# A change to a kernel

A Trainium2 kernel in Tile for eight cores. Each change is traced through the code before it is run; then its result is given, and at the end why.

## The inputs

From the reference program:

~~~python
D_MODEL = 2048
BATCH = 1
SEQ = 512
DEPTH = 1
CHUNK = 64
EPS = 1e-6
A_HEADS = 8
A_HEAD_DIM = 128
A_WIDTH = A_HEADS * A_HEAD_DIM
B_HEADS = 8
B_HEAD_DIM = 128
B_WIDTH = B_HEADS * B_HEAD_DIM
Q_RANK = 512
KV_RANK = 256
IDX_HEADS = 16
IDX_DIM = 128
TOPK_MAX = 256
Q_BLOCK = 128
REL_BUCKETS = 32
REL_MAX_DIST = 128
SPLIT_SIZES = (A_WIDTH, A_WIDTH, A_WIDTH, A_WIDTH,
               Q_RANK, KV_RANK, IDX_DIM, IDX_HEADS, B_WIDTH,
               D_MODEL, D_MODEL)
SPLIT_POINTS = tuple(sum(SPLIT_SIZES[:i + 1]) for i in range(len(SPLIT_SIZES) - 1))
IN_WIDTH = sum(SPLIT_SIZES)
kernel_name = 'hgrn2_dsa_gated_hybrid_block'
F32 = jnp.float32
_drawn_inputs = setup_float32
def setup_float32(seed: int = 0) -> dict:
    key = jax.random.key(0)
    ks = jax.random.split(key, 20)
    nrm = lambda k, shape, scale: jax.random.normal(k, shape, F32) * scale
    return {
        'x': nrm(ks[0], (BATCH, SEQ, D_MODEL), 1.0),
        'norm_w': 1.0 + nrm(ks[1], (DEPTH, D_MODEL), 0.02),
        'w_in': nrm(ks[2], (DEPTH, D_MODEL, IN_WIDTH), D_MODEL ** -0.5),
        'lb_table': nrm(ks[3], (DEPTH + 1, A_WIDTH), 0.1),
        'gnorm_a': 1.0 + nrm(ks[4], (DEPTH, A_HEAD_DIM), 0.02),
        'q_norm_w': 1.0 + nrm(ks[5], (DEPTH, Q_RANK), 0.02),
        'kv_norm_w': 1.0 + nrm(ks[6], (DEPTH, KV_RANK), 0.02),
        'w_uq': nrm(ks[7], (DEPTH, Q_RANK, B_WIDTH), Q_RANK ** -0.5),
        'w_qidx': nrm(ks[8], (DEPTH, Q_RANK, IDX_HEADS * IDX_DIM), Q_RANK ** -0.5),
        'w_ukv': nrm(ks[9], (DEPTH, KV_RANK, 2 * B_WIDTH), KV_RANK ** -0.5),
        'kidx_norm_w': 1.0 + nrm(ks[10], (DEPTH, IDX_DIM), 0.02),
        'kidx_norm_b': nrm(ks[11], (DEPTH, IDX_DIM), 0.02),
        'w_pa': nrm(ks[12], (DEPTH, A_WIDTH, D_MODEL), A_WIDTH ** -0.5),
        'w_pb': nrm(ks[13], (DEPTH, B_WIDTH, D_MODEL), B_WIDTH ** -0.5),
        'w_out': nrm(ks[14], (DEPTH, D_MODEL, D_MODEL), D_MODEL ** -0.5),
        'rel_bias': nrm(ks[15], (REL_BUCKETS, B_HEADS), 0.5),
        'final_norm_w': 1.0 + nrm(ks[16], (D_MODEL,), 0.02),
    }
def setup_float32(seed=0):
    import zlib
    import numpy as np
    out = dict(_drawn_inputs(seed))
    spreads = {}
    factors = {'norm_w': 4.827,
     'lb_table': 8.0,
     'gnorm_a': 8.0,
     'q_norm_w': 8.0,
     'kv_norm_w': 8.0,
     'kidx_norm_w': 8.0,
     'kidx_norm_b': 8.0,
     'rel_bias': 3.052,
     'final_norm_w': 2.902}
    for name, (base, spread) in spreads.items():
        noise = np.random.default_rng([zlib.crc32(name.encode()), seed]).standard_normal(out[name].shape)
        drawn = base * np.exp(spread * noise) if base else spread * noise
        out[name] = __import__('jax').numpy.asarray(drawn.astype(out[name].dtype))
    for name, factor in factors.items():
        out[name] = (out[name] * factor).astype(out[name].dtype)
    return out
def setup_inputs():
    return {k: jnp.asarray(v).astype(jnp.bfloat16) for k, v in setup_float32(0).items()}
~~~

## The kernel

This version passes the check below. Parts that the changes do not touch are left out, as marked.

~~~python
import math
import numpy as np
import ml_dtypes
from concourse import mybir, bass
from concourse.libnrt import PhysicalAddress, get_dma_mask_from_physical, logical_to_physical_core_id
F32 = mybir.dt.float32
F32R = mybir.dt.float32r
BF = mybir.dt.bfloat16
I32 = mybir.dt.int32
U16 = mybir.dt.uint16
ALU = mybir.AluOpType
ACT = mybir.ActivationFunctionType
AX = mybir.AxisListType
ALL8 = [list(range(8))]
NEG = -1.0e30
EPS = 1e-6
WIN = 3
HM_AFTER = 5
NE = 8
ARMS = 512
# ... lines 21 to 28 stand in the diff
def _buckets(rel):
    n = np.abs(rel)
    base = np.where(rel > 0, 16, 0)
    large = 8 + (np.log(np.maximum(n, 1).astype(np.float32) / np.float32(8)) / np.float32(math.log(128 / 8))
                 * np.float32(8)).astype(np.int32)
    large = np.minimum(large, 15)
    return base + np.where(n < 8, n, large)
def _consts():
# ... lines 37 to 48 left out
    for h in (64, 32, 16, 8, 4, 2, 1):
        masks.append((s // (2 * h) == t // (2 * h)) & (s % (2 * h) < h) & (t % (2 * h) >= h))
    masks.append(s == t)
# ... lines 52 to 61 left out
def kernel(tc, ins, outs):
# ... lines 63 to 65 left out
    d_cf = nc.inline_tensor(cf_np, name="c_cf")
    d_cb = nc.inline_tensor(cb_np, name="c_cb")
    d_onehot = nc.inline_tensor(onehot_np, name="c_onehot")
    d_pen = nc.inline_tensor(pen_np, name="c_pen")
    d_inv = nc.inline_tensor(inv_np, name="c_inv")
    d_mask = nc.inline_tensor(mask_np, name="c_mask")
    pid = nc.sync.partition_id()
    w_in = ins["w_in"]
    V, S, G, T = nc.vector, nc.scalar, nc.gpsimd, nc.tensor
# ... lines 75 to 81 stand in the diff
            tc.manual_schedule():
        pool_tag = {id(pm): "m", id(pt): "t", id(pb): "b"}
        def W(shape, nm):
            return wp.tile(shape, BF, name=nm, tag="w")
        def bank(pool, nm, dt=F32, shape=(128, 512)):
            return pool.tile(list(shape), dt, name=nm, tag=pool_tag[id(pool)])
        kall = sb.tile([128, 8, 128], BF, name="kall")
        ckall = sb.tile([128, 8, 128], F32R, name="ckall")
# ... lines 90 to 96 stand in the diff
        yaall = yy[:, 0]
        yball = yy[:, 1]
        big = []
        def load(o, i, eng=None, throttle=True):
            d = (eng or nc.sync).dma_start(out=o, in_=i)
            if throttle:
                if len(big) >= WIN:
# ... lines 104 to 136 stand in the diff
        sdiv = cst.tile([64, 3], F32, name="sdiv")
        V.memset(sdiv[:, 0:1], 1.0 / 512)
        V.memset(sdiv[:, 1:2], 1.0 / 256)
        V.memset(sdiv[:, 2:3], 1.0 / 128)
        one1 = cst.tile([128, 1], F32, name="one1")
        V.memset(one1[:], 1.0)
        L = {}
        def load_main(off, nm):
            t = W([128, 16, 128], nm)
            load(t[:], w_in[0, :, bass.ds(pid * 128 + off, 128)].rearrange("(k p) f -> p k f", p=128))
            L[nm] = t
        def load_m(off, nm):
            L[nm] = []
            for hf in range(2):
                t = W([128, 8, 256], f"{nm}{hf}")
                load(t[:], w_in[0, 1024 * hf:1024 * (hf + 1), bass.ds(pid * 256 + off, 256)].rearrange("(k p) f -> p k f", p=128))
# ... lines 153 to 164 stand in the diff
            load_main(1024, "w_f")
            load_main(0, "w_q")
            pen2 = cst.tile([128, 256], F32, name="pen2")
            inv = cst.tile([128, 512], BF, name="inv")
            for hf in range(2):
                nc.sync.dma_start(out=pen2[64 * hf:64 * hf + 64, :], in_=d_pen[bass.ds(pid, 1), 256 * hf:256 * hf + 256].to_broadcast([64, 256]))
            nc.sync.dma_start(out=inv[:], in_=d_inv[bass.ds(pid, 1), :].to_broadcast([128, 512]))
            L["pen2"], L["inv"] = pen2, inv
            oneh = cst.tile([32, 576], BF, name="oneh")
            nc.sync.dma_start(out=oneh[:], in_=d_onehot[bass.ds(pid, 1), :, :].rearrange("o b u -> (o b) u"))
            rb = cst.tile([32, 8], BF, name="rb")
            nc.sync.dma_start(out=rb[:], in_=ins["rel_bias"][:, :])
            L["oneh"], L["rb"] = oneh, rb
            load_main(2048, "w_i")
            masks = cst.tile([128, 8, 128], U16, name="masks")
# ... lines 180 to 182 left out
            for k in range(2):
                t = cst.tile([128, 2048], BF, name=f"wukv{k}")
                load(t[:], ins["w_ukv"][0, 128 * k:128 * (k + 1), :])
                L["wukv"].append(t)
            L["wuq"] = []
            for k in range(2):
                t = W([128, 2, 1024], f"wuq{k}")
                load(t[:], ins["w_uq"][0, 256 * k:256 * (k + 1), :].rearrange("(k p) f -> p k f", p=128))
                L["wuq"].append(t)
# ... lines 192 to 210 stand in the diff
                cc.wait_inc(cc.sems[i], inc, acquire=[dst])
            xT = pt.tile([128, 16, 64], BF, name="xT", tag="t")
            xw = sb.tile([128, 16, 64], F32, name="xw", tag="T4a")
            HL = sb.tile([128, 16, 2, 64], BF, name="HL", tag="T4b")
            sq = sb.tile([64, 2048], BF, name="sq", tag="T4e")
            ms = sb.tile([64, 2], F32, name="ms")
# ... lines 217 to 222 stand in the diff
                V.tensor_tensor(out=xw[:, ks, :], in0=xT[:, ks, :], in1=nw[:, ks].unsqueeze(2).to_broadcast([128, 8, 64]), op=ALU.mult)
                S.copy(HL[:, ks, 0, :], xw[:, ks, :])
                V.tensor_tensor(out=HL[:, ks, 1, :], in0=xw[:, ks, :], in1=HL[:, ks, 0, :], op=ALU.subtract)
            S.activation(out=sq[:, 1024:2048], in_=x_tok[:, 1024:2048], func=ACT.Square, accum_out=ms[:, 1:2])
            mse = sb.tile([64, 1], F32, name="mse")
            V.tensor_tensor(out=mse[:], in0=ms[:, 0:1], in1=ms[:, 1:2], op=ALU.add)
# ... lines 229 to 242 stand in the diff
                l = HL[:, k, :, :]
                w = wc[k // 2]
                T.matmul(c1[:], l, w[:, k % 2, 0:512], start=(k == 0), stop=(k == 15))
                T.matmul(c2[:, 0:400], l, w[:, k % 2, 512:912], start=(k == 0), stop=(k == 15))
            for k in range(4):
                cmm(k)
            rsp = bank(pt, "rsp")
            T.matmul(rsp[:, 0:64], rsb[:], ident[0:64, 0:64], start=True, stop=True)
            rs_bc = sb.tile([128, 64], F32, name="rs_bc")
            V.tensor_copy(rs_bc[:], rsp[:, 0:64])
            hm = sb.tile([128, 16, 64], BF, name="hm", tag="T2a")
            h_op = V.tensor_tensor(out=hm[:], in0=xw[:], in1=rs_bc[:].unsqueeze(1).to_broadcast([128, 16, 64]), op=ALU.mult)
            tc.add_manual_dep(h_op.ins, wc_d[HM_AFTER].ins.name, mybir.DependencyInfo(mybir.DependencyClass.Sync, mybir.DependencyReason.DATA), reason="send order")
# ... lines 256 to 261 stand in the diff
                def step(i):
                    def go():
                        if i == 0:
                            st["ps"] = bank(pm, nm)
                        for k in range(16 * i // n, 16 * (i + 1) // n):
                            T.matmul(st["ps"][:], wget(k), hTv[:, :, k, :], start=(k == 0), stop=(k == 15))
                        if i == n - 1:
                            post(st["ps"])
# ... lines 270 to 276 stand in the diff
                            L[nm] = sb.tile([128, 2, 512], F32, name=nm, tag=dst)
# ... lines 278 to 284 stand in the diff
            scr = sb.tile([64, 512], F32, name="scr", tag="T2b")
            mu = sb.tile([64, 1], F32, name="mu")
            kc = sb.tile([64, 128], F32, name="kc")
            rstd = sb.tile([64, 3], F32, name="rstd")
# ... lines 289 to 294 left out
            def cnorm():
                S.copy(clo[:, 512:912], c2[64:128, 0:400])
                V.tensor_tensor(out=c_sb[:, 512:912], in0=c2[0:64, 0:400], in1=clo[:, 512:912], op=ALU.add)
                S.copy(clo[:, 0:512], c1[64:128, :])
                V.reduce_sum(out=mu[:], in_=c_sb[:, 768:896], axis=AX.X)
                V.tensor_scalar(out=mu[:], in0=mu[:], scalar1=1.0 / 128, scalar2=None, op0=ALU.mult)
                V.tensor_scalar(out=kc[:], in0=c_sb[:, 768:896], scalar1=mu[:], scalar2=None, op0=ALU.subtract)
                S.activation(out=scr[:, 0:256], in_=c_sb[:, 512:768], func=ACT.Square, accum_out=st3[:, 1:2])
                S.activation(out=scr[:, 0:128], in_=kc[:], func=ACT.Square, accum_out=st3[:, 2:3])
                V.tensor_tensor(out=c_sb[:, 0:512], in0=c1[0:64, :], in1=clo[:, 0:512], op=ALU.add)
                S.activation(out=scr[:], in_=c_sb[:, 0:512], func=ACT.Square, accum_out=st3[:, 0:1])
                V.scalar_tensor_tensor(out=st3[:, 1:3], in0=st3[:, 1:3], scalar=1.0, in1=sdiv[:, 1:3], op0=ALU.mult, op1=ALU.mult)
                V.tensor_scalar(out=st3[:, 1:3], in0=st3[:, 1:3], scalar1=em[:], scalar2=None, op0=ALU.add)
                rsqrt(rstd[:, 1:3], st3[:, 1:3], 64, 2)
                V.tensor_scalar(out=kc[:], in0=kc[:], scalar1=rstd[:, 2:3], scalar2=None, op0=ALU.mult)
                V.tensor_scalar(out=c_sb[:, 512:768], in0=c_sb[:, 512:768], scalar1=rstd[:, 1:2], scalar2=None, op0=ALU.mult)
# ... lines 311 to 317 stand in the diff
                T.transpose(tk[:, 128:192], c_sb[:, 640:768], ident[0:64, 0:64])
                V.tensor_scalar(out=k32[:], in0=tk[:, 0:64], scalar1=vf[:, 6:7], scalar2=vf[:, 7:8], op0=ALU.mult, op1=ALU.add)
# ... lines 320 to 325 stand in the diff
                V.tensor_tensor(out=cq32[:], in0=tq[:, 0:256].rearrange("p (a t) -> p a t", a=4), in1=vf[:, 0:4].unsqueeze(2).to_broadcast([128, 4, 64]), op=ALU.mult)
                V.tensor_copy(cqh[:, 0], cq32[:])
                V.tensor_tensor(out=cqh[:, 1], in0=cq32[:], in1=cqh[:, 0], op=ALU.subtract)
                V.tensor_tensor(out=ck[:], in0=tk[:, 64:192].rearrange("p (a t) -> p a t", a=2), in1=vf[:, 4:6].unsqueeze(2).to_broadcast([128, 2, 64]), op=ALU.mult)
                bcast(1, ckall[:], ck[:].rearrange("p a t -> p (a t)"))
                wiv = c_sb[:, 896:912].rearrange("p (i two) -> p i two", two=2)
# ... lines 332 to 339 stand in the diff
                        L["qi"] = sb.tile([128, 2, 16, 64], BF, name="qi", tag="T4e")
                    qi = L["qi"]
                    ps = bank(pb, f"qi{qd}")
                    for h in range(4):
                        n = 0
                        for k in range(4):
                            for a in range(2):
                                T.matmul(ps[:, 64 * h:64 * h + 64], L["wqi"][qd][:, k, 128 * h:128 * h + 128], cqh[:, a, k, :], start=(n == 0), stop=(n == 7))
                                n += 1
                    psv = ps[:, 0:256].rearrange("p (h t) -> p h t", h=4)
                    S.copy(qi[:, 0, 4 * qd:4 * qd + 4, :], psv)
                    V.tensor_tensor(out=qi[:, 1, 4 * qd:4 * qd + 4, :], in0=psv, in1=qi[:, 0, 4 * qd:4 * qd + 4, :], op=ALU.subtract)
                return go
            def score(i):
                def go():
                    qi = L["qi"]
                    ps = bank(pb, f"sc{i}")
                    for n, (a, b) in enumerate(((0, 0), (0, 1), (1, 0))):
                        T.matmul(ps[:], qi[:, a, 2 * i:2 * i + 2, :], kav[:, :, b, :], start=(n == 0), stop=(n == 2))
                    if i == 0:
                        L["acc"] = sb.tile([128, 512], F32, name="acc", tag="T2a")
                    acc = L["acc"]
                    if i == 0:
                        V.tensor_scalar(out=acc[:], in0=ps[:], scalar1=0.0, scalar2=wsel[:, i:i + 1], op0=ALU.max, op1=ALU.mult)
                    else:
                        rl = rot.tile([128, 512], F32, name="rl", tag="r2k", bufs=4)
# ... lines 366 to 375 stand in the diff
            oth = sb.tile([128, 128], F32, name="oth")
            thr = sb.tile([128, 1], F32, name="thr")
            selm = sb.tile([128, 512], BF, name="selm")
            def foldf():
                ps = bank(pb, "fold")
                T.matmul(ps[:], fold, L["acc"][:], start=True, stop=True)
                L["fold"] = ps
                V.tensor_tensor(out=sk[0:64, :], in0=ps[0:64, 0:256], in1=L["pen2"][0:64, :], op=ALU.add)
                V.tensor_tensor(out=sk[64:128, :], in0=ps[64:128, 256:512], in1=L["pen2"][64:128, :], op=ALU.add)
# ... lines 385 to 391 left out
            def thresh():
                S.copy(oth[0:64, :], m8[64:128, :])
                V.tensor_copy(oth[64:128, :], m8[0:64, :])
                rev = bass.AP(oth[:].tensor, oth[:].offset + 127, [list(oth[:].ap[0]), [-1, 128]])
                V.tensor_tensor(out=m8[:], in0=m8[:], in1=rev, op=ALU.max)
# ... lines 397 to 403 stand in the diff
            TE = TK + RD * 16
            at(TE, thresh)
            cum = sb.tile([128, 512], F32, name="cum")
            kA = sb.tile([128, 512], BF, name="kA")
# ... lines 408 to 412 left out
            def post_f(ps):
                sg = sb.tile([128, 512], F32, name="sg", tag="a2", bufs=2)
                S.activation(out=sg[:], in_=ps[:], func=ACT.Sigmoid)
                f = sb.tile([128, 512], F32, name="f", tag="a2", bufs=2)
                V.tensor_scalar(out=f[:], in0=sg[:], scalar1=lbd[:, 2:3], scalar2=lbd[:, 1:2], op0=ALU.mult, op1=ALU.add)
                V.tensor_scalar(out=kA[:], in0=f[:], scalar1=-1.0, scalar2=1.0, op0=ALU.mult, op1=ALU.add)
                lf = sb.tile([128, 512], F32, name="lf", tag="a2", bufs=2)
                S.activation(out=lf[:], in_=f[:], func=ACT.Ln)
                V.tensor_tensor_scan(out=cum[:], data0=one1[:].to_broadcast([128, 512]), data1=lf[:], initial=0.0, op0=ALU.mult, op1=ALU.add)
# ... lines 422 to 429 stand in the diff
                        L["vps"] = bank(pm, "m_i")
                    vps = L["vps"]
                    for k in range(16):
                        for a in range(2):
                            T.matmul(vps[64 * a:64 * a + 64, 128 * b:128 * b + 128], hTv[:, 2 * b + a, k, :], L["w_i"][:, k, :], start=(k == 0), stop=(k == 15))
                    if b == 3:
                        S.copy(vA[:], vps[:].rearrange("p (b f) -> p b f", b=4))
                return go
            for b in range(4):
                at(39.5 + 1.1 * b, val(b))
            def bias1():
                bv = sb.tile([8, 576], BF, name="bv")
                for a, (lo, n) in enumerate(((0, 512), (512, 64))):
                    bp = bank(pt, f"bp{a}")
# ... lines 444 to 457 stand in the diff
                for h in range(8):
                    n = 0
                    for k in range(4):
                        for a in range(2):
                            T.matmul(ps[:, 64 * h:64 * h + 64], L["wuq"][k // 2][:, k % 2, h * 128:(h + 1) * 128], cqh[:, a, k, :], start=(n == 0), stop=(n == 7))
                            n += 1
                psv = ps[:].rearrange("p (h t) -> p h t", h=8)
                S.copy(qt[:, 0], psv)
                V.tensor_tensor(out=qt[:, 1], in0=psv, in1=qt[:, 0], op=ALU.subtract)
                L["qt"] = qt
            at(42.2, qproj)
            def wkt(h2):
                def go():
                    if h2 == 0:
                        L["wkT"] = sb.tile([128, 8, 256], BF, name="wkT", tag="T4c")
                    wukv = L["wukv"]
                    tp = pt.tile([128, 4, 256], BF, name="tp", tag="t")
                    for hh in range(4):
                        h = 4 * h2 + hh
                        for c in range(2):
                            T.transpose(tp[:, hh, 128 * c:128 * c + 128], wukv[c][:, 256 * h:256 * h + 128], identb)
                    S.copy(L["wkT"][:, 4 * h2:4 * h2 + 4, :], tp[:])
                return go
            at(41.0, wkt(0))
# ... lines 482 to 541 left out
            def pcy(i):
                def go():
                    PT = L["PT"]
                    if i == 0:
                        L["pc"] = sb.tile([128, 2, 512], BF, name="pc", tag="T2a")
                        L["yo"] = bank(pm, "yo")
                    pc, yo = L["pc"], L["yo"]
                    ps = bank(pb, f"pc{i}")
                    cs = slice(128 * i, 128 * i + 128)
                    for c in range(2):
                        for b in range(4):
                            T.matmul(ps[:, 128 * c:128 * c + 128], ckt[:, b, 128 * c:128 * c + 128], PT[:, b, cs], start=(b == 0), stop=(b == 3))
                    S.copy(pc[:, :, cs], ps[:, 0:256].rearrange("p (c t) -> p c t", c=2))
                    for h in (2 * i, 2 * i + 1):
                        for c in range(2):
                            T.matmul(yo[:, 64 * h:64 * h + 64], L["wukv"][c][:, 256 * h + 128:256 * h + 256], pc[:, c, 64 * h:64 * h + 64], start=(c == 0), stop=(c == 1))
                return go
            TA = TE + 1.2
            for i in range(4):
                at(TA + 0.8 * i, mx_(i))
                at(TA + 1.5 + 0.8 * i, pt_(i))
                at(TA + 2.9 + 0.8 * i, pcy(i))
            def ybf():
                yb = sb.tile([128, 512], BF, name="yb")
                V.tensor_tensor(out=yb[:], in0=L["yo"][:], in1=bgT[:].rearrange("p r t -> p (r t)"), op=ALU.mult)
# ... lines 567 to 573 stand in the diff
                S.activation(out=ga[:], in_=ps[:], func=ACT.Silu)
                G.tensor_scalar(out=ga[:], in0=ga[:], scalar1=vf[:, 8:9], scalar2=None, op0=ALU.mult)
            def post_b(ps):
                S.activation(out=bg[:].rearrange("p r t -> p (r t)"), in_=ps[:], func=ACT.Silu)
                bcast(3, bgT[:], bg[:], "R p S f -> S p R f", a2a=True)
            m_gate((55.0, 60.0), "smb", "T4b", "w_mb")
            main_T(46.0, "m_g", lambda k: L["w_g"][:, k, :], post_g)
            main_T(50.3, "m_b", lambda k: L["w_b"][:, k, :], post_b)
            def lev_d(li, h):
                def go():
# ... lines 584 to 586 left out
                    D = rot.tile([128, nb, 2, h], F32, name="D", tag="r2k", bufs=4)
                    G.tensor_tensor(out=D[:, :, 0, :], in0=ref, in1=cv[:, :, 0, :], op=ALU.subtract)
                    G.tensor_tensor(out=D[:, :, 1, :], in0=cv[:, :, 1, :], in1=ref, op=ALU.subtract)
                    E = rot.tile([128, nb, 2, h], BF, name="E", tag="E", bufs=3)
                    S.activation(out=E[:].rearrange("p b two h -> p (b two h)"), in_=D[:].rearrange("p b two h -> p (b two h)"), func=ACT.Exp)
                    L[f"E{h}"] = E
                return go
            def lev_m(li, h):
                def go():
                    E = L[f"E{h}"]
                    Gt = rot.tile([128, 512], BF, name="Gt", tag="Gt", bufs=2)
# ... lines 598 to 635 left out
            def obr():
                ops = bank(pt, "ops")
                so = sb.tile([128, 4], F32, name="so")
                for b in range(4):
                    terms = [(Ad[:, b, :], b)]
                    if b == 1:
                        terms.append((A128[:, 0, :], 0))
                    if b == 3:
                        terms.append((A128[:, 1, :], 2))
                    if b >= 2:
                        terms += [(A256[:, s_, 128 * (b - 2):128 * (b - 1)], s_) for s_ in range(2)]
                    for n, (l, s_) in enumerate(terms):
                        T.matmul(ops[:, 128 * b:128 * b + 128], l, vA[:, s_, :], start=(n == 0), stop=(n == len(terms) - 1))
                for b in range(4):
                    sqo = rot.tile([128, 128], BF, name="sqo", tag="sqo")
                    S.activation(out=sqo[:], in_=ops[:, 128 * b:128 * b + 128], func=ACT.Square, accum_out=so[:, b:b + 1])
                V.tensor_scalar(out=so[:], in0=so[:], scalar1=1.0 / 128, scalar2=EPS * 128, op0=ALU.mult, op1=ALU.add)
                ro = sb.tile([128, 4], F32, name="ro")
                rsqrt(ro[:], so[:], 128, 4)
                on = sb.tile([128, 4, 128], BF, name="on")
                V.tensor_tensor(out=on[:], in0=ops[:].rearrange("p (b f) -> p b f", b=4), in1=ro[:].unsqueeze(2).to_broadcast([128, 4, 128]), op=ALU.mult)
                L["on"] = on
            def yaf():
                tp = pt.tile([128, 4, 128], BF, name="otp", tag="t")
                for b in range(4):
                    T.transpose(tp[:, b, :], L["on"][:, b, :], identb)
                ya = sb.tile([128, 512], BF, name="ya")
                V.tensor_tensor(out=ya[:], in0=tp[:].rearrange("p b f -> p (b f)"), in1=L["ga"][:], op=ALU.mult)
# ... lines 664 to 674 stand in the diff
            at(TY + 1, mtf)
            def paf(j):
                def go():
                    ps = bank(pm, "pa")
                    for k in range(8):
                        T.matmul(ps[:], L["w_pa"][:, k, 128 * j:128 * j + 128], yaall[:, k, :], start=(k == 0), stop=(k == 7))
                    t1 = rot.tile([128, 512], F32, name="t1", tag="r2k", bufs=4)
# ... lines 682 to 696 stand in the diff
            at(TP + 2.1, paf(1))
            at(TP + 4.2, pbf(0))
            at(TP + 6.3, pbf(1))
# ... lines 700 to 736 stand in the diff
~~~

## The check

Each version is built for the chip and then run in the instruction-level simulator with its race detector on. The run must end, and the outputs must be finite and agree with the reference within bounds. A version can fail by a data race, a semaphore race, a deadlock, NaN or inf, wrong values, a read of memory that it has not written, or a refusal by the build. The simulator fills memory that was never written with NaN and refuses most reads of bytes that still belong to an earlier tile. Tile gives a tile its slot at its first write; tiles of one tag take their slots in the order in which the code first writes them, while other ready work may be reordered; a deadlock over slots is found when the kernel is built.

## Change 1, to the kernel above

~~~diff
--- before.py
+++ after.py
@@ -21,8 +21,8 @@
 def input_shard_spec():
     ax = ("core_a", "core_b", "hbm")
     return {
-        "x": (None, ax, None),
-        "lb_table": (None, ax),
+        "w_out": (None, None, ax),
+        "final_norm_w": (ax,),
         "w_pa": (None, None, ax),
         "w_pb": (None, None, ax),
     }
@@ -75,7 +75,7 @@
     plan = []
     def at(t, fn):
         plan.append((t, len(plan), fn))
-    with tc.sbuf_pool(name="wp", bufs=16) as wp, tc.sbuf_pool(name="cst", bufs=1) as cst, \
+    with tc.sbuf_pool(name="wp", bufs=12) as wp, tc.sbuf_pool(name="cst", bufs=1) as cst, \
             tc.sbuf_pool(name="sb", bufs=1) as sb, tc.sbuf_pool(name="rot", bufs=2) as rot, \
             tc.psum_pool(name="pm", bufs=2) as pm, tc.psum_pool(name="pt", bufs=2) as pt, \
             tc.psum_pool(name="pb", bufs=4) as pb, tc.tile_pool(name="dr", bufs=1, space=bass.MemoryType.DRAM) as dr, \
@@ -90,7 +90,9 @@
         hT = sb.tile([128, 8, 1024], BF, name="hT", tag="H16")
         yy = sb.tile([128, 2, 8, 512], BF, name="yy")
         bgT = sb.tile([128, 8, 64], BF, name="bgT")
-        ma = sb.tile([128, 8, 128], BF, name="ma")
+        mah = [sb.tile([128, 8, 512], BF, name=f"ma{h}") for h in range(2)]
+        zsall = [sb.tile([128, 8, 2], F32, name=f"zsall{h}") for h in range(2)]
+        fa = sb.tile([128, 2, 2, 8, 256], BF, name="fa")
         hTv = hT[:].rearrange("p r (k t) -> p r k t", k=16)
         ckv = ckall[:].rearrange("p r (a t) -> p r a t", a=2)
         kav = kall[:].rearrange("p r (a t) -> p r a t", a=2)
@@ -104,33 +106,35 @@
                     tc.add_manual_dep(d.ins, big[-WIN].ins.name, mybir.DependencyInfo(mybir.DependencyClass.Sync, mybir.DependencyReason.DATA), reason="load order")
                 big.append(d)
             return d
-        x_tok = sb.tile([64, 2048], BF, name="x_tok")
+        x_tok = sb.tile([64, 2048], BF, name="x_tok", tag="T4d")
         identb3 = cst.tile([128, 3, 128], BF, name="identb3")
-        nc.scalar.dma_start(out=identb3[:], in_=d_cb[:, :].rearrange("p (a f) -> p a f", a=3))
+        vrow = cst.tile([32, 128], BF, name="vrow")
         identb = identb3[:, 0, :]
         flip = identb3[:, 1, :]
         negi = identb3[:, 2, :]
-        nw = cst.tile([128, 16], BF, name="nw")
         for hf in range(2):
-            nc.sync.dma_start(out=x_tok[:, 1024 * hf:1024 * hf + 1024], in_=ins["x"][0, :, 1024 * hf:1024 * hf + 1024])
-        with nc.allow_non_contiguous_dma("norm vectors"):
-            nc.scalar.dma_start(out=nw[:], in_=ins["norm_w"][0].rearrange("(k p) -> p k", p=128))
+            nc.sync.dma_start(out=x_tok[:, 1024 * hf:1024 * hf + 1024], in_=ins["x"][0, bass.ds(pid * 64, 64), 1024 * hf:1024 * hf + 1024])
+        nc.sync.dma_start(out=identb3[:], in_=d_cb[:, :].rearrange("p (a f) -> p a f", a=3))
+        VROWS = ((0, 16, ins["norm_w"][0]), (16, 4, ins["q_norm_w"][0]), (20, 2, ins["kv_norm_w"][0]), (22, 1, ins["kidx_norm_w"][0]),
+                 (23, 1, ins["kidx_norm_b"][0]), (24, 1, ins["gnorm_a"][0]), (25, 1, ins["lb_table"][0]), (26, 1, ins["lb_table"][1]))
+        for lo, n, src in VROWS[:1]:
+            nc.sync.dma_start(out=vrow[lo:lo + n, :], in_=src.rearrange("(k p) -> k p", p=128))
         wc = []
         wc_d = []
         for i in range(8):
             t = W([128, 2, 912], f"wc{i}")
             wc_d.append(load(t[:], w_in[0, 256 * i:256 * (i + 1), 4096:5008].rearrange("(k p) f -> p k f", p=128)))
             wc.append(t)
+            if i == 2:
+                for lo, n, src in VROWS[1:]:
+                    if lo >= 25:
+                        src = src[bass.ds(pid * 128, 128)]
+                    nc.sync.dma_start(out=vrow[lo:lo + n, :], in_=src.rearrange("(k p) -> k p", p=128))
         identf2 = cst.tile([128, 2, 128], F32, name="identf2")
-        nc.scalar.dma_start(out=identf2[:], in_=d_cf[:, :].rearrange("p (a f) -> p a f", a=2))
+        nc.sync.dma_start(out=identf2[:], in_=d_cf[:, :].rearrange("p (a f) -> p a f", a=2))
         ident = identf2[:, 0, :]
         fold = identf2[:, 1, :]
-        vecs = cst.tile([128, 11], BF, name="vecs")
-        with nc.allow_non_contiguous_dma("norm vectors"):
-            for lo, n, src in ((0, 4, ins["q_norm_w"][0]), (4, 2, ins["kv_norm_w"][0]), (6, 1, ins["kidx_norm_w"][0]),
-                               (7, 1, ins["kidx_norm_b"][0]), (8, 1, ins["gnorm_a"][0]),
-                               (9, 1, ins["lb_table"][0]), (10, 1, ins["lb_table"][1])):
-                nc.scalar.dma_start(out=vecs[:, lo:lo + n], in_=src.rearrange("(k p) -> p k", p=128))
+        nw = cst.tile([128, 16], F32, name="nw")
         vf = cst.tile([128, 11], F32, name="vf")
         nhalf = cst.tile([128, 4], F32, name="nhalf")
         V.memset(nhalf[:], -0.5)
@@ -153,12 +157,8 @@
                 L[nm].append(t)
         def loads2():
             L["wqi"] = []
-            for k in range(2):
-                t = W([128, 4, 512], f"wqi{k}")
-                load(t[:], ins["w_qidx"][0, :, 512 * k:512 * k + 512].rearrange("(k p) f -> p k f", p=128))
-                L["wqi"].append(t)
             load_m(6032, "w_ma")
-            for k in range(2, 4):
+            for k in range(4):
                 t = W([128, 4, 512], f"wqi{k}")
                 load(t[:], ins["w_qidx"][0, :, 512 * k:512 * k + 512].rearrange("(k p) f -> p k f", p=128))
                 L["wqi"].append(t)
@@ -192,19 +192,26 @@
         def loads3():
             load_main(3072, "w_g")
             load_main(5008, "w_b")
+        def loads4():
             load_m(8080, "w_mb")
             for nm in ("w_pa", "w_pb"):
-                t = cst.tile([128, 8, 256], BF, name=nm)
+                t = W([128, 8, 256], nm)
                 load(t[:], ins[nm][0].rearrange("(k p) f -> p k f", p=128))
                 L[nm] = t
+        def loads5():
             L["wo"] = []
-            for k in range(16):
-                t = W([128, 2048], f"wo{k}")
-                load(t[:], ins["w_out"][0, 128 * k:128 * (k + 1), :])
+            for k in range(2):
+                t = W([128, 8, 256], f"wo{k}")
+                load(t[:], ins["w_out"][0, 1024 * k:1024 * (k + 1), :].rearrange("(k p) f -> p k f", p=128))
                 L["wo"].append(t)
+            xc = sb.tile([128, 4, 256], BF, name="xc")
+            nc.sync.dma_start(out=xc[:], in_=ins["x"][0, :, bass.ds(pid * 256, 256)].rearrange("(b p) f -> p b f", p=128))
+            fnw = cst.tile([128, 256], BF, name="fnw")
+            nc.sync.dma_start(out=fnw[:], in_=ins["final_norm_w"][:].partition_broadcast(128))
+            L["xc"], L["fnw"] = xc, fnw
         def rsqrt(o, v, P, n):
             G.tensor_tensor(out=o, in0=v, in1=nhalf[0:P, 0:n], op=ALU.pow)
-        with tc.collective(replica_groups=ALL8, shared_outs=[kall[:], ckall[:], hT[:], yy[:], bgT[:], ma[:]], sems=7) as cc:
+        with tc.collective(replica_groups=ALL8, shared_outs=[kall[:], ckall[:], hT[:], yy[:], bgT[:], mah[0][:], mah[1][:], zsall[0][:], zsall[1][:], fa[:]], sems=12) as cc:
             def bcast(i, dst, src, pattern="R p f -> S p R f", a2a=False):
                 kw = dict(rearrange=pattern) if a2a else dict(repeat=pattern)
                 inc = cc.remote_dma_broadcast_einops(dst, src, remote_sem=cc.sems[i], **kw)
@@ -217,6 +224,9 @@
             lbd = sb.tile([128, 4], F32, name="lbd")
             for k in range(16):
                 T.transpose(xT[:, k, :], x_tok[:, 128 * k:128 * (k + 1)], identb[0:64, 0:64])
+            nwp = pt.tile([128, 32], BF, name="nwp", tag="t")
+            T.transpose(nwp[:, 0:16], vrow[0:16, :], identb[0:16, 0:16])
+            V.tensor_copy(nw[:], nwp[:, 0:16])
             S.activation(out=sq[:, 0:1024], in_=x_tok[:, 0:1024], func=ACT.Square, accum_out=ms[:, 0:1])
             for hf in range(2):
                 ks = slice(8 * hf, 8 * hf + 8)
@@ -229,14 +239,10 @@
             V.tensor_scalar(out=mse[:], in0=mse[:], scalar1=1.0 / 2048, scalar2=EPS, op0=ALU.mult, op1=ALU.add)
             rs = sb.tile([64, 1], F32, name="rs")
             rsqrt(rs[:], mse[:], 64, 1)
-            V.tensor_copy(vf[:], vecs[:])
             rsb = sb.tile([64, 128], F32, name="rsb")
             V.tensor_copy(rsb[:], rs[:].to_broadcast([64, 128]))
             em = sb.tile([64, 1], F32, name="em")
             V.tensor_scalar(out=em[:], in0=mse[:], scalar1=EPS, scalar2=None, op0=ALU.mult)
-            V.tensor_tensor(out=lbd[:, 0:1], in0=vf[:, 9:10], in1=vf[:, 10:11], op=ALU.subtract)
-            S.activation(out=lbd[:, 1:2], in_=lbd[:, 0:1], func=ACT.Sigmoid)
-            S.activation(out=lbd[:, 2:3], in_=lbd[:, 0:1], func=ACT.Sigmoid, scale=-1.0)
             c1 = bank(pb, "c1")
             c2 = bank(pb, "c2")
             def cmm(k):
@@ -256,6 +262,13 @@
             bcast(2, hT[:], hm[:].rearrange("p k t -> p (k t)"))
             for k in range(4, 16):
                 cmm(k)
+                if k == 9:
+                    vp = pt.tile([128, 32], BF, name="vp", tag="t")
+                    T.transpose(vp[:, 0:27], vrow[0:27, :], identb[0:27, 0:27])
+                    V.tensor_copy(vf[:], vp[:, 16:27])
+                    V.tensor_tensor(out=lbd[:, 0:1], in0=vf[:, 9:10], in1=vf[:, 10:11], op=ALU.subtract)
+                    S.activation(out=lbd[:, 1:2], in_=lbd[:, 0:1], func=ACT.Sigmoid)
+                    S.activation(out=lbd[:, 2:3], in_=lbd[:, 0:1], func=ACT.Sigmoid, scale=-1.0)
             loads2()
             def main_T(t0, nm, wget, post, n=8, dt=0.53):
                 st = {}
@@ -270,7 +283,7 @@
                     return go
                 for i in range(n):
                     at(t0 + dt * i, step(i))
-            def m_gate(t0, nm, dst, wn):
+            def m_gate(t0, nm, dst, wn, dts=(0.53, 0.53)):
                 def post(j):
                     def go(ps):
                         if j == 0 and nm not in L:
@@ -278,7 +291,7 @@
                         S.activation(out=L[nm][:, j, :], in_=ps[:], func=ACT.Tanh, scale=0.5)
                     return go
                 for j in range(2):
-                    main_T(t0[j], nm, lambda k, j=j: L[wn][k // 8][:, k % 8, 128 * j:128 * j + 128], post(j))
+                    main_T(t0[j], nm, lambda k, j=j: L[wn][k // 8][:, k % 8, 128 * j:128 * j + 128], post(j), dt=dts[j])
             c_sb = sb.tile([64, 912], F32, name="c_sb", tag="T4c")
             clo = sb.tile([64, 912], F32, name="clo", tag="T4d")
             st3 = sb.tile([64, 3], F32, name="st3")
@@ -311,7 +324,7 @@
                 V.tensor_scalar(out=st3[:, 0:1], in0=st3[:, 0:1], scalar1=1.0 / 512, scalar2=em[:], op0=ALU.mult, op1=ALU.add)
                 rsqrt(rstd[:, 0:1], st3[:, 0:1], 64, 1)
                 V.tensor_scalar(out=c_sb[:, 0:512], in0=c_sb[:, 0:512], scalar1=rstd[:, 0:1], scalar2=None, op0=ALU.mult)
-            def ctrans():
+            def ctransk():
                 tk = bank(pt, "tk")
                 T.transpose(tk[:, 0:64], kc[:], ident[0:64, 0:64])
                 T.transpose(tk[:, 64:128], c_sb[:, 512:640], ident[0:64, 0:64])
@@ -320,6 +333,9 @@
                 V.tensor_copy(khl[:, 0, :], k32[:])
                 V.tensor_tensor(out=khl[:, 1, :], in0=k32[:], in1=khl[:, 0, :], op=ALU.subtract)
                 bcast(0, kall[:], khl[:].rearrange("p a t -> p (a t)"))
+                L["tk"] = tk
+            def ctransq():
+                tk = L["tk"]
                 tq = bank(pt, "tq")
                 for k in range(4):
                     T.transpose(tq[:, 64 * k:64 * k + 64], c_sb[:, 128 * k:128 * k + 128], ident[0:64, 0:64])
@@ -332,8 +348,9 @@
                 S.copy(wsel[0:64, :], wiv[:, :, 0])
                 S.copy(wsel[64:128, :], wiv[:, :, 1])
             at(16.5, cnorm)
-            at(20.5, ctrans)
-            m_gate((17.0, 22.0), "sma", "T4a", "w_ma")
+            at(20.0, ctransk)
+            at(21.3, ctransq)
+            main_gate_a = m_gate((20.2, 24.6), "sma", "T4a", "w_ma", (0.53, 0.8))
             def qidx(qd):
                 def go():
                     if qd == 0:
@@ -366,10 +383,10 @@
                         S.activation(out=rl[:], in_=ps[:], func=ACT.Relu)
                         V.scalar_tensor_tensor(out=acc[:], in0=rl[:], scalar=wsel[:, i:i + 1], in1=acc[:], op0=ALU.mult, op1=ALU.add)
                 return go
-            for qd, t in enumerate((22.8, 24.2, 26.0, 27.6)):
+            for qd, t in enumerate((24.5, 26.2, 27.8, 29.4)):
                 at(t, qidx(qd))
             for i in range(8):
-                at(27.8 + 0.85 * i, score(i))
+                at(27.2 + 0.85 * i, score(i))
             sk = sb.tile([128, 256], F32, name="sk")
             wk = sb.tile([128, 256], F32, name="wk")
             m8 = sb.tile([128, 128], F32, name="m8")
@@ -397,7 +414,7 @@
                 V.tensor_reduce(out=thr[:], in_=m8[:], axis=AX.X, op=ALU.min)
                 V.scalar_tensor_tensor(out=selm[:], in0=L["fold"][:], scalar=thr[:], in1=L["inv"][:], op0=ALU.is_lt, op1=ALU.max)
             at(34.8, foldf)
-            TK = 36.0
+            TK = 35.5
             RD = 1.05
             for it in range(16):
                 at(TK + RD * it, rnd(it))
@@ -422,8 +439,8 @@
                 G.memset(Ad[:], 0.0)
             def post_q(ps):
                 S.activation(out=qA[:], in_=ps[:], func=ACT.Silu)
-            main_T(28.2, "m_f", lambda k: L["w_f"][:, k, :], post_f, dt=0.8)
-            main_T(34.9, "m_q", lambda k: L["w_q"][:, k, :], post_q)
+            main_T(31.2, "m_f", lambda k: L["w_f"][:, k, :], post_f)
+            main_T(35.6, "m_q", lambda k: L["w_q"][:, k, :], post_q)
             def val(b):
                 def go():
                     if b == 0:
@@ -444,14 +461,18 @@
                     T.matmul(bp[0:8, 0:n], L["rb"][:], L["oneh"][:, lo:lo + n], start=True, stop=True)
                     S.copy(bv[:, lo:lo + n], bp[0:8, 0:n])
                 d_bv = dr.tile([8, 576], BF, name="d_bv")
-                nc.scalar.dma_start(out=d_bv[:], in_=bv[:])
+                nc.sync.dma_start(out=d_bv[:], in_=bv[:])
+                L["d_bv"] = d_bv
+            def bias2():
+                d_bv = L["d_bv"]
                 bias = sb.tile([128, 4, 512], BF, name="bias", tag="T4e")
                 for h in range(8):
                     src = d_bv[:]
                     tap = bass.AP(src.tensor, src.offset + h * 576, [[1, 64], [1, 512]])
-                    nc.scalar.dma_start(out=bias[64 * (h % 2):64 * (h % 2) + 64, h // 2, :], in_=tap)
+                    nc.sync.dma_start(out=bias[64 * (h % 2):64 * (h % 2) + 64, h // 2, :], in_=tap)
                 L["bias"] = bias
-            at(37.5, bias1)
+            at(33.2, bias1)
+            at(36.0, bias2)
             def qproj():
                 qt = sb.tile([128, 2, 8, 64], BF, name="qt", tag="T2b")
                 ps = bank(pb, "qps")
@@ -567,7 +588,9 @@
                 bcast(5, yball, yb[:])
             TY = TA + 6.5
             at(TY, ybf)
-            at(36.0, loads3)
+            at(35.0, loads3)
+            at(43.0, loads4)
+            at(45.0, loads5)
             bg = sb.tile([128, 8, 64], BF, name="bg")
             def post_g(ps):
                 ga = L["ga"] = sb.tile([128, 512], F32, name="ga", tag="a2", bufs=2)
@@ -664,11 +687,6 @@
                 bcast(4, yaall, ya[:])
             at(T9 + 1.3, obr)
             at(T9 + 3.8, yaf)
-            def fnwl():
-                fnw = sb.tile([64, 2048], BF, name="fnw", tag="T4d")
-                nc.sync.dma_start(out=fnw[:], in_=ins["final_norm_w"][:].partition_broadcast(64))
-                L["fnw"] = fnw
-            at(TY + 1, fnwl)
             t1s = {}
             def mtf():
                 L["mt"] = sb.tile([128, 8, 2, 64], BF, name="mt", tag="T2b")
@@ -682,15 +700,20 @@
                     V.scalar_tensor_tensor(out=t1[:], in0=L["sma"][:, j, :], scalar=1.0, in1=ps[:], op0=ALU.add, op1=ALU.mult)
                     t1s[j] = t1
                 return go
-            def pbf(j):
+            def pbf(h):
                 def go():
                     ybv = yball.rearrange("p r (h t) -> p r h t", h=8)
                     ps = bank(pm, "pbm")
-                    for k in range(8):
-                        T.matmul(ps[:], L["w_pb"][:, k, 128 * j:128 * j + 128], ybv[:, :, k, :], start=(k == 0), stop=(k == 7))
-                    t2 = rot.tile([128, 512], F32, name="t2", tag="r2k", bufs=4)
-                    V.scalar_tensor_tensor(out=t2[:], in0=L["smb"][:, j, :], scalar=1.0, in1=ps[:], op0=ALU.add, op1=ALU.mult)
-                    V.tensor_tensor(out=L["mt"][:, :, j, :], in0=t1s[j][:].rearrange("p (r t) -> p r t", r=8), in1=t2[:].rearrange("p (r t) -> p r t", r=8), op=ALU.add)
+                    for j in range(2):
+                        for k in range(8):
+                            T.matmul(ps[:, 256 * j:256 * j + 256], L["w_pb"][:, k, 128 * j:128 * j + 128], ybv[:, 4 * h:4 * h + 4, k, :], start=(k == 0), stop=(k == 7))
+                    hs = slice(256 * h, 256 * h + 256)
+                    t2 = rot.tile([128, 2, 256], F32, name="t2", tag="r2k", bufs=4)
+                    mt = sb.tile([128, 2, 256], BF, name=f"mt{h}")
+                    V.scalar_tensor_tensor(out=t2[:], in0=L["smb"][:, :, hs], scalar=1.0, in1=ps[:].rearrange("p (j t) -> p j t", j=2), op0=ALU.add, op1=ALU.mult)
+                    for j in range(2):
+                        V.tensor_tensor(out=mt[:, j, :], in0=t1s[j][:, hs], in1=t2[:, j, :], op=ALU.add)
+                    bcast(6 + h, mah[h][:], mt[:].rearrange("p j t -> p (j t)"))
                 return go
             TP = max(TY, T9 + 3.8) + 4
             at(TP, paf(0))
@@ -700,37 +723,45 @@
             plan.sort(key=lambda p: (p[0], p[1]))
             for _, _, fn in plan:
                 fn()
-            bcast(6, ma[:], L["mt"][:].rearrange("p r j t -> p r (j t)"), "R p S f -> S p R f", a2a=True)
-        zp = [bank(pb, f"z{n}") for n in range(4)]
-        mav = ma[:].rearrange("p r (j t) -> p r j t", j=2)
-        wo, fnw = L["wo"], L["fnw"]
-        for k in range(16):
-            half = k % 2
-            for n in range(4):
-                T.matmul(zp[n][64 * half:64 * half + 64, :], mav[:, k // 2, k % 2, :], wo[k][:, 512 * n:512 * n + 512], start=(k < 2), stop=(k >= 14))
-        zs = sb.tile([64, 4], F32, name="zs")
-        zz = [sb.tile([64, 1024], F32, name=f"zz{i}", tag="T4" + "ab"[i]) for i in range(2)]
-        z = [zz[n // 2][:, 512 * (n % 2):512 * (n % 2) + 512] for n in range(4)]
-        for n in range(4):
-            ns = slice(512 * n, 512 * n + 512)
-            zl = rot.tile([64, 512], F32, name="zl", tag="r2k", bufs=4)
-            V.scalar_tensor_tensor(out=zl[:], in0=zp[n][64:128, :], scalar=0.5, in1=x_tok[:, ns], op0=ALU.mult, op1=ALU.add)
-            V.scalar_tensor_tensor(out=z[n], in0=zp[n][0:64, :], scalar=0.5, in1=zl[:], op0=ALU.mult, op1=ALU.add)
-            zq = rot.tile([64, 512], BF, name="zq", tag="r1k", bufs=4)
-            S.activation(out=zq[:], in_=z[n], func=ACT.Square, accum_out=zs[:, n:n + 1])
-        zt = sb.tile([64, 1], F32, name="zt")
-        V.reduce_sum(out=zt[:], in_=zs[:], axis=AX.X)
-        V.tensor_scalar(out=zt[:], in0=zt[:], scalar1=1.0 / 2048, scalar2=EPS, op0=ALU.mult, op1=ALU.add)
-        zr = sb.tile([64, 1], F32, name="zr")
-        rsqrt(zr[:], zt[:], 64, 1)
-        fin = sb.tile([64, 2048], BF, name="fin", tag="T4c")
-        for n in range(2):
-            ns = slice(1024 * n, 1024 * n + 1024)
-            V.scalar_tensor_tensor(out=fin[:, ns], in0=zz[n][:], scalar=zr[:], in1=fnw[:, ns], op0=ALU.mult, op1=ALU.mult)
-        for n in range(2):
-            ns = slice(1024 * n, 1024 * n + 1024)
-            fa = sb.tile([64, 8, 1024], BF, name="fa", tag="H16")
-            with tc.collective(replica_groups=ALL8, shared_outs=[fa[:]], sems=1) as c2_:
-                inc = c2_.remote_dma_broadcast_einops(fa[:], fin[:, ns], remote_sem=c2_.sems[0], repeat="R p f -> S p R f")
-                c2_.wait_inc(c2_.sems[0], inc, acquire=[fa[:]])
-            nc.sync.dma_start(out=out[0, :, ns].rearrange("(r t) f -> t r f", r=8), in_=fa[:])
+            z = sb.tile([128, 4, 256], F32, name="z", tag="T4e")
+            fin = sb.tile([128, 2, 2, 256], BF, name="fin", tag="T4c")
+            wo, xc, fnw = L["wo"], L["xc"], L["fnw"]
+            zs = [sb.tile([128, 2], F32, name=f"zs{h}") for h in range(2)]
+            zr = [sb.tile([128, 2], F32, name=f"zr{h}") for h in range(2)]
+            def outp(h):
+                mav = mah[h][:].rearrange("p r (j t) -> p r j t", j=2)
+                for b in range(2):
+                    bb = 2 * h + b
+                    ps = bank(pb, f"z{bb}")
+                    for k in range(16):
+                        T.matmul(ps[:, 0:256], mav[:, k // 2, k % 2, 128 * b:128 * b + 128], wo[k // 8][:, k % 8, :], start=(k == 0), stop=(k == 15))
+                    V.scalar_tensor_tensor(out=z[:, bb, :], in0=ps[:, 0:256], scalar=0.5, in1=xc[:, bb, :], op0=ALU.mult, op1=ALU.add)
+                    zq = rot.tile([128, 256], BF, name="zq", tag="zq", bufs=2)
+                    S.activation(out=zq[:], in_=z[:, bb, :], func=ACT.Square, accum_out=zs[h][:, b:b + 1])
+                bcast(8 + h, zsall[h][:], zs[h][:])
+            def norm(h):
+                V.tensor_reduce(out=zr[h][:], in_=zsall[h][:].rearrange("p r b -> p b r"), axis=AX.X, op=ALU.add)
+                V.tensor_scalar(out=zr[h][:], in0=zr[h][:], scalar1=1.0 / 2048, scalar2=EPS, op0=ALU.mult, op1=ALU.add)
+                rsqrt(zr[h][:], zr[h][:], 128, 2)
+                for b in range(2):
+                    V.scalar_tensor_tensor(out=fin[:, h, b, :], in0=z[:, 2 * h + b, :], scalar=zr[h][:, b:b + 1], in1=fnw[:], op0=ALU.mult, op1=ALU.mult)
+            def send(h):
+                for arm in tc.SwitchCoreId([mybir.EngineType.Pool], n=ARMS):
+                    rank = arm.logical % 8
+                    dst = logical_to_physical_core_id((arm.logical - rank) % 128, arm.node_id_4 & 1, trn_type="TRN2")
+                    free = get_dma_mask_from_physical(arm.pa.phys, dst)
+                    mask = sum(1 << e for e in [e for e in range(16) if free >> e & 1][:NE])
+                    pa = PhysicalAddress.from_phys(dst, node_id=arm.node_id_4)
+                    cc.remote_dma(fa[:, h, :, rank, :], fin[:, h], remote_sem=cc.sems[10 + h],
+                                  pid=pa.pnc, routing_id=pa.rid, dma_engine_mask=mask)
+                    if h == 1 and rank == 0:
+                        for hh in range(2):
+                            cc.wait_inc(cc.sems[10 + hh], 8 * NE, acquire=[fa[:, hh]])
+                            nc.gpsimd.dma_start(out=out[0, 256 * hh:256 * hh + 256, :].rearrange("(b p) f -> p b f", p=128),
+                                                in_=fa[:, hh].rearrange("p b r f -> p b (r f)"))
+            outp(0)
+            outp(1)
+            norm(0)
+            send(0)
+            norm(1)
+            send(1)
~~~

### Trace

1. Hunks in order.
 - Shard spec: `x` and `lb_table` become whole, `w_out` and `final_norm_w` are sharded.
 - `wp` goes from 16 to 12 slots. `ma` becomes `mah[2]`, `zsall[2]`, `fa`.
 - `x_tok` joins tag T4d. `vrow` replaces the strided loads of `nw`/`vecs`. Constants move to the sync queue.
 - `wqi` and `w_ma` are reordered; loads3 splits into loads3/4/5; `w_pa`, `w_pb`, `wo` use tag w; `xc`, `fnw` are new.
 - Sems go from 7 to 12. `nwp` and `vp` join PSUM tag t; `vf`, `lbd` are made at k == 9.
 - `ctrans` splits in two. Plan times move for m_gate, qidx, score, TK, m_f, m_q, bias1/bias2.
 - `fnwl` is removed. `pbf` is now per token half. The tail becomes outp/norm/send with remote sends to rank 0.

2. Shards. `x[0, bass.ds(pid * 64, 64), ...]` gives [64,1024] into `x_tok`, the 64 tokens the old shard gave. `lb_table[r][bass.ds(pid * 128, 128)]` gives 128 values. `w_out` becomes [2048,256] and `final_norm_w` [256]. `pid` comes from `nc.sync`, and every DMA using it is on `nc.sync`. The rank order matches `w_pa`'s sharding, already paired with `pid * 256` in `load_m`. Closed.

3. vrow. Rows: 16+4+2+1+1+1+1+1 = 27. The `nwp` transpose reads rows 0:16, written by `VROWS[:1]`. The `vp` transpose reads 0:27, written by both groups, the second issued at i == 2. Columns 16:27 land in `vf` as 0:4 q, 4:6 kv, 6, 7 kidx, 8 gnorm, 9 and 10 lb, the old layout. Is an odd count of 27 bf16 outputs harmful? The Trainium skill's PSUM page says a 2-byte transpose writes pairs and an odd count zeroes the half-word after the last element. That is column 27, which nobody reads. `nw` is written before the `xw` product; `vf` before cnorm's successors. Closed.

4. PSUM tag t, two slots. Order is xT, nwp, rsp, vp, tk, tq. xT is released by the two `xw` products, which need only `nw`; nwp is released by its copy. rsp takes one slot and vp another. `tk` is now held from 20.0 to 21.3, and tq takes the second slot. Does anything else of pt come between? m_gate uses pm, cnorm uses c1/c2, bias1 is at 33.2, wkt at 41.0. No third tile asks. Closed.

5. x_tok on T4d. Its readers are the 16 transposes and two Squares. `clo`, same tag, is first written in cnorm at 16.5, after all of them. The old late reader (`in1=x_tok[:, ns]`) is gone, replaced by `xc`. Old `fnw` on T4d is gone too. Closed.

6. wp with 12 slots. Every tile is at most 4096 bytes. wc0..7 take 8, w_ma0/1, wqi0, wqi1 take 4. Then wqi2 waits for wc0, wqi3 wc1, w_f wc2, w_q wc3, w_i wc4, wuq0 wc5, wuq1 wc6, all freed by `cmm(0..13)`, written before loads2. loads3 at 35.0: w_g takes wc7's, w_b an old w_ma or wqi slot. Last w_ma reader: 24.6 + 0.8*7 = 30.2; last wqi reader: 29.4. loads4 and loads5 need 6 more: five w_ma/wqi slots plus w_f, whose last step is 31.2 + 0.53*7 = 34.91. No load waits on work written later. Closed.

7. The sync queue. Could a waiting load block a DMA its own release needs? The d_bv store is at 33.2 and follows loads2, whose slot waits are only cmm reads. The `HM_AFTER` dependency is on wc5. No cycle.

8. Order of the moved plan. qidx at 24.5, 26.2, 27.8, 29.4 fills four heads each. score(0) at 27.2 reads heads 0,1; score(2) at 28.9 reads 4,5 from qd1; score(4) at 30.6 reads 8,9 from qd2; score(6) at 32.3 reads 12,13 from qd3 at 29.4. score(7) is at 33.15, before foldf at 34.8 and rnd(0) at 35.5. `cqh` and `wsel` are written at 21.3. Tag T4e: sq, qi (last read 33.15), bias at 36.0, z at the end. Closed.

9. pm, two banks. m_gate j=0 runs 20.2 to 23.91, j=1 24.6 to 30.2, m_f to 34.91, m_q 35.6 to 39.31, val 39.5 to 42.8, m_g from 46. At most one or two are live. post_f moves from 33.8 to 34.91 and post_q from 38.61 to 39.31. The times of the level steps that read `cum` and `qA` are in left-out lines; their order cannot be shown, and no verdict rests on it.

10. pbf(h). `ybv[:, 4*h:4*h+4, k, :]` is 4 ranks x 64 = 256 tokens, matching `hs`. Both j share one bank. Does the second `start` at columns 256:512 spoil j=0? The PSUM page says it clears bits, not data, and j=0 has had its stop. `t2` is 2048 bytes, like `t1`. With two `t1` and two `t2` four r2k slots suffice. `t1s[j]` for both j are written by paf at TP and TP+2.1, before TP+4.2. `L["mt"]` is allocated but never written or read, so it takes no slot. Closed.

11. outp. `mah[h]` is [128,8,512]; bcast from [128,512] uses sems 6 and 7 and waits with acquire. lhsT k is rank k//2, half k%2, so row 256*(k//2)+128*(k%2)+p = 128k+p, matching `wo[k // 8][:, k % 8]`. Output is [128 tokens,256]. Tokens are 256h+128b+p; xc's bb = 2h+b agrees. One PSUM input per V op, 16 matmuls accumulate in order. Four z banks in pb are requested after its earlier users. Correct values.

12. norm. `zsall[h]` [128,8,2] over sems 8, 9; the reduction over r leaves [128,2], matching `zr[h]` and `nhalf[0:128, 0:2]`. The sum over 8 x 256 is divided by 2048. `fnw` is this rank's 256 columns. GpSimd touches only SBUF here. Closed.

13. send. Each arm writes `fa[:, h, :, rank, :]` [128,2,256] from `fin[:, h]`, the same shape; rank slices are disjoint. Sems 10 and 11 exist with `sems=12`, one per half, so no other increment can meet the wait. The wait of 8*NE = 64 matches 8 senders with masks of 8 engines, if each engine adds one; the Trainium skill's DMA page has each participating engine post +1. Only rank 0 waits, and only rank 0 receives. The store's `p b (r f)` puts rank r at columns 256r, right. norm(1) writes `fin[:, 1]`, disjoint from send(0)'s read.

14. Output ownership. Was `out` written on every core before? Yes; now only rank 0 writes. Whether the other ranks' `out` counts is not set in the printed lines. The untouched head has `NE`, `ARMS` and the address imports, which serve just this send, so the form fits the setup, though it is not proof.

15. Space. Removed: 16384 (wp), 4096 (x_tok), 8192 (w_pa, w_pb), 2048 (ma), 4096 (r1k if unused elsewhere). Added: 16384 (mah), 16384 (fa), 2048 (xc), 2048 (mt), 1024 (zq), 512 (fnw), small ones. Net about 4 KiB. The total cannot be formed from the printed lines.

16. Weighing. No fault is certain. The riskiest new access is rank 0's read of `fa`, closed by `cc.wait_inc(cc.sems[10 + hh], 8 * NE, acquire=[fa[:, hh]])`. Residual doubts are the engine count in the mask, non-root `out`, and SBUF growth. The forecast is a pass.

Verdict before the run: it passes the check (chance of passing: 71 in 100).

### Result

The version was refused by the build.

~~~text
AssertionError: expected contiguous dims after the partition dim: ap=[[8192, 128], [2048, 2], [1, 256]]
~~~

## Trying a fix

The build wants everything after an access pattern's partition dim to be one contiguous run. The refused pattern is the destination `fa[:, h, :, rank, :]` in `send`. `fa` is `[128, 2, 2, 8, 256]`, so a partition is 2 * 2 * 8 * 256 = 8192 elements, one `b` step is 8 * 256 = 2048 with count 2, and the last dim is 256 with step 1. The two blocks of a sender lie 2048 apart because the rank dim stands inside `b`. The change's `fa` line and its `cc.remote_dma` set this off; step 13 compared shapes only. A repair must give each sender one run of 512 elements per half. Putting the rank outside `b` does that with one send and the count of 64 kept; the local store then has to undo the order.

~~~diff
--- before.py
+++ after.py
@@ -93,5 +93,5 @@
         mah = [sb.tile([128, 8, 512], BF, name=f"ma{h}") for h in range(2)]
         zsall = [sb.tile([128, 8, 2], F32, name=f"zsall{h}") for h in range(2)]
-        fa = sb.tile([128, 2, 2, 8, 256], BF, name="fa")
+        fa = sb.tile([128, 2, 8, 512], BF, name="fa")
         hTv = hT[:].rearrange("p r (k t) -> p r k t", k=16)
         ckv = ckall[:].rearrange("p r (a t) -> p r a t", a=2)
@@ -753,11 +753,13 @@
                     mask = sum(1 << e for e in [e for e in range(16) if free >> e & 1][:NE])
                     pa = PhysicalAddress.from_phys(dst, node_id=arm.node_id_4)
-                    cc.remote_dma(fa[:, h, :, rank, :], fin[:, h], remote_sem=cc.sems[10 + h],
+                    cc.remote_dma(fa[:, h, rank, :], fin[:, h].rearrange("p b f -> p (b f)"), remote_sem=cc.sems[10 + h],
                                   pid=pa.pnc, routing_id=pa.rid, dma_engine_mask=mask)
                     if h == 1 and rank == 0:
                         for hh in range(2):
                             cc.wait_inc(cc.sems[10 + hh], 8 * NE, acquire=[fa[:, hh]])
-                            nc.gpsimd.dma_start(out=out[0, 256 * hh:256 * hh + 256, :].rearrange("(b p) f -> p b f", p=128),
-                                                in_=fa[:, hh].rearrange("p b r f -> p b (r f)"))
+                            for b in range(2):
+                                lo = 256 * hh + 128 * b
+                                nc.gpsimd.dma_start(out=out[0, lo:lo + 128, :].rearrange("p (r f) -> p r f", r=8),
+                                                    in_=fa[:, hh, :, 256 * b:256 * b + 256])
             outp(0)
             outp(1)
~~~

The destination becomes `[[8192, 128], [1, 512]]` and the source `[[1024, 128], [1, 512]]`, both contiguous. Each store takes 128 tokens and places rank r's 256 columns at 256 * r, so values hold. Space and the count of 8 * NE per half are unchanged, and every store reads bytes acquired by the same wait. The risks are faults hidden behind the refusal: the engine count in the mask, output ownership, slots and the SBUF total. A pass is likely. Chance of passing: 72 in 100.

The patched version was refused by the build.

~~~text
ValueError: Not enough space for pool "rot" with 18.75 kb per partition, max_allocated=0 in MemoryType.SB. There was 11.46875 kb per partition left
Pool allocated at kernel.py:79
~~~

### A second try, on top of the first

The run shows that the first fault is gone: no contiguity refusal is left, and one that it hid now shows. The message says that `rot` needs 18.75 kb per partition and that 11.46875 kb were left, so 7.28125 kb are missing. The change frees 16 kb by `bufs=12` in `wp`, but adds 16 kb each for `mah` and `fa`, besides `xc`, `mt` and smaller tiles; these additions set it off, as step 15 left open. A repair must free 7.28125 kb. `mah` and `fa` receive peers' data, so lending their bytes is risky. Two `wp` slots of 4096 bytes give 8 kb. With ten slots the 19 tiles up to `wuq1` exceed 10 plus eight freed `wc`, so `wuq1` has to wait for readers of `w_ma` or `wqi`, and here the `wuq` loads are to be written after them.

~~~diff
--- before.py
+++ after.py
@@ -76,5 +76,5 @@
     def at(t, fn):
         plan.append((t, len(plan), fn))
-    with tc.sbuf_pool(name="wp", bufs=12) as wp, tc.sbuf_pool(name="cst", bufs=1) as cst, \
+    with tc.sbuf_pool(name="wp", bufs=10) as wp, tc.sbuf_pool(name="cst", bufs=1) as cst, \
             tc.sbuf_pool(name="sb", bufs=1) as sb, tc.sbuf_pool(name="rot", bufs=2) as rot, \
             tc.psum_pool(name="pm", bufs=2) as pm, tc.psum_pool(name="pt", bufs=2) as pt, \
@@ -185,4 +185,5 @@
                 load(t[:], ins["w_ukv"][0, 128 * k:128 * (k + 1), :])
                 L["wukv"].append(t)
+        def loadsq():
             L["wuq"] = []
             for k in range(2):
@@ -589,4 +590,5 @@
             TY = TA + 6.5
             at(TY, ybf)
+            at(30.5, loadsq)
             at(35.0, loads3)
             at(43.0, loads4)
~~~

There are now 19.46875 kb for the 18.75 kb of `rot`. In order, `wuq1` can take `w_ma0` (last read at 27.0), `w_g` `w_ma1` (30.2), `w_b`, `w_mb` and `w_pa` the `wqi` slots (29.4), `w_pb` `w_f` (34.91), `wo0` `w_q` (39.31) and `wo1` `w_i` (42.8), each before its load. `qproj` at 42.2 still finds `wuq`. Space is tight, and the send's count or mask could still fail, but a pass is likelier. Chance of passing: 71 in 100.

The patched version passed the check.

The second run confirms that the contiguous slice and source and the ten-slot `wp` pass together; the patched version was not run on a chip. The patch cures both faults. It gives up two more weight slots and the early place of the `wuq` loads. No run tested `loadsq` alone. The second try puts both `wuq` loads after readers of `w_ma` and `wqi`: by its own count only `wuq1` needs one of their slots, since `wuq0` can take the slot of `wc7`. The first try states its rule too widely: the passing patch has plain stores whose source `fa[:, hh, :, 256 * b:256 * b + 256]` is not one run after the partition dim. Nor must a sender have one run of 512 elements per half: two sends of 256 elements each would also have contiguous destinations, with twice the count; no run tried that. The slice and the source were changed together, so no run shows that the source had to be flattened.

## Why change 1 failed

Two rules decide this case.

The builder accepts an SBUF destination of `cc.remote_dma` only if it is contiguous after the partition dim; the first message prints the pattern of that destination. Before the change the printed pushes had whole tiles or whole halves as destinations, and the final `fa` was filled by a broadcast.

The pools together must fit one partition; this rule comes from the second message. Before the change the final `fa` carried `tag="H16"`, the tag of `hT`, and so added no bytes of its own, while `ma` took 2048 bytes. Afterwards the new `fa` and `mah` stand untagged in `sb` for the whole kernel. Fewer slots for `wp` pay for them, but a slot can be reused only after its tile's last reader, so the count of slots and the places of the loads have to be chosen together.

On a chip. The build refuses this version, so no program exists and nothing reaches a chip.

The trace in hindsight. Step 13 went wrong: it settled on "the same shape" and disjoint rank slices without forming the steps. In the other pushes several sources are flattened, as in `mt[:].rearrange("p j t -> p (j t)")`, and the destinations are whole tiles or whole halves such as `yball`, so they give no example of a slice like `fa[:, h, :, rank, :]`.

Step 16 named rank 0's read of `fa` as the riskiest access and so looked past the send's own address pattern. Its forecast of a pass was wrong.

Step 15 found a net growth and rightly said that the printed lines give no total, but its "about 4 KiB" is too low. The version before the change fitted, and this one misses by 7.28125 kb, so the growth is at least that. The figure counts 4096 bytes of `r1k` as removed on the unproved condition that nothing else uses the tag; without them its own sum is 7.5 KiB plus the small tiles. Step 16 kept the growth as a doubt, and it was the second fault. The doubts about the mask count and the non-root `out` were not faults that stopped the patched version, which keeps both forms.

To carry over. When a change sends into a slice of an SBUF tile by `cc.remote_dma`, write out the slice's [step, count] pairs: the dims after the partition must form one contiguous run, so an index fixed to the right of a dim that keeps a count above 1 is refused, while `fa[:, h, rank, :]` of the repair, with every dim left of `rank` fixed too, is accepted. When a change adds untagged tiles, treat a net growth of SBUF as an open fault until the pools are shown to fit.
